# A change to a kernel

A Trainium2 kernel in Tile. Each change is traced through the code before it is run; then its result is given, and at the end why.

## The inputs

From the reference program:

~~~python
D_MODEL = 2048
BATCH = 1
SEQ = 256
DEPTH = 1
MIX_WIDTH = D_MODEL
RWKV_WIDTH = MIX_WIDTH // 2
RWKV_HEAD = 64
RWKV_HEADS = RWKV_WIDTH // RWKV_HEAD
DECAY_LORA = 64
AAA_LORA = 64
GATE_LORA = 160
RWKV_LN_EPS = 64e-5
ATT_WIDTH = MIX_WIDTH - RWKV_WIDTH
ATT_HEAD = 128
ATT_HEADS = ATT_WIDTH // ATT_HEAD
ATT_KV_HEADS = 2
IDX_HEADS = 16
IDX_HEAD = 64
TOPK_MAX = 256
Q_BLOCK = 128
ROPE_THETA = 500000.0
N_MEM = 256
CROSS_HEADS = 4
CROSS_HEAD = 128
D_FF = 4 * D_MODEL
NORM_EPS = 1e-5
RWKV_SPLITS = (RWKV_WIDTH, RWKV_WIDTH, RWKV_WIDTH, DECAY_LORA, AAA_LORA, GATE_LORA)
ATT_SPLITS = (ATT_WIDTH, ATT_KV_HEADS * ATT_HEAD, ATT_KV_HEADS * ATT_HEAD,
              IDX_HEADS * IDX_HEAD, IDX_HEAD, IDX_HEADS)
RWKV_COLS = sum(RWKV_SPLITS)
ATT_COLS = sum(ATT_SPLITS)
IN_COLS = RWKV_COLS + ATT_COLS
CHUNK = 64
N_META = 16
HEAD_DIM = 128
SB_HEADS = 8
FOX_HEADS = 8
SB_WIDTH = SB_HEADS * HEAD_DIM
FOX_WIDTH = FOX_HEADS * HEAD_DIM
MIX_WIDTH_2 = SB_WIDTH + FOX_WIDTH
def setup_inputs(seed=0):
    out = dict(first_inputs(seed))
    for name, value in second_inputs(seed + 1).items():
        if name != "x":
            out[name + "_2"] = value
    return out
def setup_inputs(seed=0):
    import zlib
    import numpy as np
    out = dict(_drawn_inputs(seed))
    spreads = {}
    factors = {'lnx_w': 3.428,
     'lnx_b': 3.432,
     'norm_cross': 7.908,
     'norm_mem': 5.568,
     'fox_q_gain_2': 5.643,
     'fox_k_gain_2': 6.148,
     'sb_out_gain_2': 8.11,
     'fox_out_gain_2': 13.262,
     'norm_ffn_2': 7.985}
    for name, (base, spread) in spreads.items():
        noise = np.random.default_rng([zlib.crc32(name.encode()), seed]).standard_normal(out[name].shape)
        drawn = base * np.exp(spread * noise) if base else spread * noise
        out[name] = jnp.asarray(drawn.astype(out[name].dtype))
    for name, factor in factors.items():
        out[name] = (out[name] * factor).astype(out[name].dtype)
    return out
~~~

## The kernel

This version passes the check below. Parts that the changes do not touch are left out, as marked.

~~~python
import math
from contextlib import ExitStack
import numpy as np
import concourse.bass as bass
import concourse.tile as tile
from concourse import mybir
F32 = mybir.dt.float32
F32R = mybir.dt.float32r
I32 = mybir.dt.int32
U32 = mybir.dt.uint32
AF = mybir.ActivationFunctionType
OP = mybir.AluOpType
AX = mybir.AxisListType
PSUM = bass.MemoryType.PSUM
S = 256
D = 2048
KT = D // 128
NMETA = 16
SP = S + NMETA
NEG = -1.0e30
MARK = -3.0e38
EXPH = math.exp(-0.5)
DFF = 8192
NKEY = 128
# ... lines 25 to 32 left out
    def rot(dh, half):
        m = np.zeros((128, 128), f)
        for o in range(128):
            i = o % dh
            if i < half:
                m[o + half, o] = -1
            elif i < 2 * half:
                m[o - half, o] = 1
        return m
# ... lines 42 to 90 left out
CA = ["bones", "cen", "id64", "r128", "r64", "gmask", "et1", "et2", "et4", "et8", "et16", "id32", "mtop",
      "cstart", "invf", "caus", "cbias"]
CB = ["sbbias", "tri", "foxbias", "hsel16"]
_A0 = 3360
W_COLS = [[(3072, 128)], [(_A0 + 2560, 64), (3328, 32), (_A0 + 2624, 16), (None, 16)], [(3200, 128)]]
_DSA = [[(_A0 + 1536 + 128 * _j, 128)] for _j in range(8)]
_DSA += [[(_A0 + 1024 + 128 * _j, 128)] for _j in range(4)]
_DSA += [[(_A0 + 128 * _j, 128)] for _j in range(8)]
KIND = [("lead", _j, 0) for _j in range(3)]
# ... lines 100 to 107 left out
NCOL_IN = len(W_COLS)
def _gather_cols(w, cols):
    out = []
    for tilecols in cols:
        for c0, n in tilecols:
            out.append(np.zeros((w.shape[0], n), w.dtype) if c0 is None else w[:, c0:c0 + n])
    return np.concatenate(out, 1)
def _blocks(w, order="cols", group=None):
    k, n = w.shape
    b = w.reshape(k // 128, 128, n // 128, 128)
    if group is None:
        b = b.transpose(2, 0, 1, 3).reshape(-1, 128, 128)
    else:
        kt = k // 128
        b = b.reshape(kt // group, group, 128, n // 128, 128).transpose(0, 3, 1, 2, 4).reshape(-1, 128, 128)
    return np.ascontiguousarray(b.reshape(-1, 8, 128, 128).transpose(0, 2, 1, 3))
def _pcol(v):
    return np.ascontiguousarray(np.asarray(v).reshape(-1, 128).T)
VEC = {}
# ... lines 127 to 129 left out
    def add(name, cols):
        VEC[name] = (sum(q.shape[1] for q in parts), cols.shape[1])
        parts.append(cols)
# ... lines 133 to 147 left out
def _tT(x):
    x = np.asarray(x)
    return np.ascontiguousarray(x.reshape(x.shape[0], KT, 128).transpose(2, 1, 0))
def _layout(inp):
# ... lines 152 to 170 left out
    o["w_up"] = _blocks(a["w_up"][0])
    o["w_down"] = _blocks(a["w_down"][0], group=16)
    o["meta"] = _tT(a["meta_tokens_2"])
    w2 = a["w_in_2"][0]
    fl = np.concatenate([w2[:, 7168:], w2[:, 7168:], np.zeros((D, 112), w2.dtype)], 1)
    qkv = w2[:, :6144].reshape(D, 2, 3, 8, 128).transpose(0, 1, 3, 2, 4).reshape(D, 6144)
    o["w_in2"] = _blocks(np.concatenate([qkv[:, :3072], fl, qkv[:, 3072:], w2[:, 6144:7168]], 1))
    o["w_out2"] = _blocks(a["w_out_2"][0])
    o["w_pq"] = _blocks(a["peer_w_query_2"][0])
    o["keys"] = np.ascontiguousarray(a["peer_sub_keys_2"][0].reshape(16, NKEY, 128).transpose(2, 0, 1))
    u = a["peer_u_2"][0].reshape(NKEY, NKEY, KT, 128)
    o["pu"] = np.ascontiguousarray(
        u.transpose(1, 3, 2, 0).reshape(NKEY, 128, 2, 8, 128).transpose(0, 2, 1, 3, 4)).reshape(2 * NKEY, 128, 8, 128)
    v = a["peer_v_2"][0].reshape(NKEY, NKEY, 2, 1024)
    o["pv"] = np.ascontiguousarray(v.transpose(1, 2, 0, 3)).reshape(2 * NKEY, 128, 8, 128)
    return o
INS = ["x", "mem", "pos", "vecs", "ident", "iota", "consts_a", "dups", "consts_b", "w_in", "lora", "gup", "w_kvc", "w_mix",
       "w_qc", "w_oc", "w_up", "w_down", "meta", "w_in2", "w_out2", "w_pq", "keys", "pu", "pv"]
EVERY1, EVERY2, EVERY3 = (6, 6, 7), 8, 6
QB = 4
RAW, PARTS = 4, 4
HS = [slice(0, 64), slice(64, 128)]
def _offsets(names):
    cc = _const_arrays()
    o, n = {}, 0
    for k in names:
        o[k] = (n, cc[k].shape[1])
        n += cc[k].shape[1]
    return o, n
class Kernel:
    def __init__(self, ctx, tc, io, out, vec):
        self.ctx, self.tc, self.nc, self.io, self.out = ctx, tc, tc.nc, io, out
        self.vec = vec
    def pool(self, name, bufs=1, ctx=None, **kw):
        return (ctx or self.ctx).enter_context(self.tc.tile_pool(name=name, bufs=bufs, **kw))
    def mm(self, out, l, r, start=True, stop=True):
        self.nc.tensor.matmul(out, l, r, start=start, stop=stop)
    def gtt(self, out, a, b, op):
        self.nc.gpsimd.tensor_tensor(out, a, b, op=op)
    def vtt(self, out, a, b, op):
        return self.nc.vector.tensor_tensor(out, a, b, op=op)
    def stt(self, out, a, s, b, op0, op1):
        return self.nc.vector.scalar_tensor_tensor(out, a, s, b, op0=op0, op1=op1)
    def ts(self, out, a, s1, s2, op0, op1=None):
        if op1 is None:
            self.nc.vector.tensor_scalar(out, a, s1, None, op0=op0)
        else:
            self.nc.vector.tensor_scalar(out, a, s1, s2, op0=op0, op1=op1)
    def act(self, out, a, f, **kw):
        self.nc.scalar.activation(out, a, f, **kw)
    def acp(self, out, a, **kw):
        return self.nc.scalar.activation(out, a, AF.Copy, **kw)
    def v(self, name, i):
        o, n = self.vec[name]
        return self.vecs[:, o + i:o + i + 1]
    def ps(self, name="ps"):
        return self.pps.tile([128, 512], F32, name=name, tag="ps")
    def half(self, ap, pin=False):
        with self.tc.high_priority():
            raw = self.praw.tile([128, 8, 128], F32, name="raw", tag="raw")
# ... lines 231 to 234 left out
            for q in range(0, 8, QB):
                h, l = (p.tile([128, QB, 128], F32R, name=n, tag=n) for p, n in ((self.phi, "whi"), (self.plo, "wlo")))
# ... lines 237 to 242 left out
    def block(w, b, n=1):
        t, o = w[b // QB], b % QB
        return t[:, o] if n == 1 else t[:, o:o + n].rearrange("p a b -> p (a b)")
    def linear(self, w, h0, ncol, nkt, xh, xl, n, evac, t0=0, c0=0, more=()):
        blk = h0 * 8
        cur = None
        for c in range(c0, c0 + ncol):
            p = self.ps("plin") if c in more else self.plin.tile([128, 512], F32, name="plin", tag="plin")
            nn = n(c) if callable(n) else n
            tt = t0(c) if callable(t0) else t0
            xs = slice(tt, tt + nn)
            for kt in range(nkt):
                if blk % 8 == 0 or cur is None:
                    cur = self.ahead.pop(0) if self.ahead else self.half(w[blk // 8])
                b = blk % 8
                hi, lo = (self.block(x, b) for x in cur)
                self.mm(p[:, :nn], hi, xh[:, kt, xs], kt == 0, False)
                self.mm(p[:, :nn], hi, xl[:, kt, xs], False, False)
                self.mm(p[:, :nn], lo, xh[:, kt, xs], False, kt == nkt - 1)
                blk += 1
                yield
            evac(c, p[:, :nn])
    def drive(self, dense, streams, every, pace=(), flush=True):
        every = every if isinstance(every, tuple) else (every,) * len(streams)
        for i, _ in enumerate(dense):
            now = [st for st, e in zip(streams, every) if i % e == e - 1 and st]
            if now:
                with ExitStack() as c:
                    for e in pace:
                        c.enter_context(self.tc.issue_after(self.last[e].ins))
                    for st in now:
                        self.step(st)
        while flush and any(streams):
            for st in streams:
                self.step(st)
    def lin(self, *a, **kw):
        for _ in self.linear(*a, **kw):
            pass
    @staticmethod
    def step(st):
        while st:
            try:
                next(st[0])
                return
            except StopIteration:
                st.pop(0)
    def split(self, hi, lo, src, scale=None):
        if scale is None:
            self.acp(hi, src)
            self.vtt(lo, src, hi.bitcast(F32), OP.subtract)
        else:
            self.acp(hi, src, scale=scale)
            self.stt(lo, src, scale, hi.bitcast(F32), OP.mult, OP.subtract)
    def rsqrt(self, y, x, scale=None, eps=None, floor=None):
        sh = list(x.shape)
        v = self.psm.tile([128, 8], F32, name="rsv", tag="rsv", bufs=4)[:sh[0], :sh[1]]
        h = self.psm.tile([128, 8], I32, name="rsh", tag="rsh", bufs=4)[:sh[0], :sh[1]]
        t = self.psm.tile([128, 8], F32, name="rst", tag="rst", bufs=4)[:sh[0], :sh[1]]
# ... lines 301 to 306 left out
        for _ in range(3):
# ... lines 308 to 310 left out
    def colsum(self, srcs, n):
        p = self.ps("pcs")
        for b in range((n + 127) // 128):
            m = min(128, n - 128 * b)
            for i, s in enumerate(srcs):
                self.mm(p[:m, b:b + 1], s[:, 128 * b:128 * b + m], self.ones[:, 0:1], i == 0, i == len(srcs) - 1)
        return p
    def bcast(self, dst, r, n, o=0):
        q = self.ps("pbc")
        for b in range((n + 127) // 128):
            m = min(128, n - 128 * b)
            self.mm(q[:, 128 * b:128 * b + m], r[:m, b:b + 1].to_broadcast([m, 128]), self.ident[:m, :m])
        self.nc.vector.tensor_copy(dst, q[:, :n])
    def small(self, name, n=2):
        return self.psm.tile([128, n], F32, name=name, tag="sm%d" % n, bufs=4)
    def run(self):
        nc, ctx = self.nc, self.ctx
        per = self.pool("per")
        self.ident = per.tile([128, 128], F32, name="ident")
        nvec = self.io["vecs"].shape[1]
        self.vecs = per.tile([128, nvec], F32, name="vecs")
        self.ones = per.tile([128, 128], F32, name="ones")
        nc.vector.memset(self.ones, 1.0)
        self.halfpi = per.tile([128, 1], F32, name="halfpi")
# ... lines 335 to 349 left out
        ts = []
# ... lines 351 to 365 left out
    def squares(self, t, acc, first, pool=False):
        if pool:
            self.gtt(t, t, t, OP.mult)
        else:
            self.act(t, t, AF.Square)
        if first:
            self.vtt(acc, t[:, 0:2], t[:, 2:4], OP.add)
        else:
            self.vtt(t[:, 0:2], t[:, 0:2], t[:, 2:4], OP.add)
            self.gtt(acc, acc, t[:, 0:2], OP.add)
    def inv_rms(self, dst, acc, eps):
        r = self.small("ldr")
        with self.tc.high_priority():
            p = self.colsum([acc[:, 0], acc[:, 1]], S)
            self.rsqrt(r, p[:, 0:2], 1.0 / D, eps)
            self.bcast(dst, r, S)
    def block1(self, c0):
# ... lines 383 to 392 left out
        ca = cp.tile([128, wid], F32, name="ca")
        C = {n: ca[:, o:o + w] for n, (o, w) in off.items()}
        self.C = C
        xh = xp.tile([128, KT, S], F32R, name="xh", tag="xh")
        xl = xp.tile([128, KT, S], F32R, name="xl", tag="xl")
        rx = ph.tile([128, S], F32, name="rx")
# ... lines 399 to 402 left out
        xacc = ph.tile([128, 2, S], F32, name="xacc")
        def xtile(q):
            tag, bufs = (("AR", 2), ("AR", 2), ("G2", 1), ("TM", 1))[q]
            return fr.tile([128, 4, S], F32, name="xq", tag=tag, bufs=bufs)
        self.load_norm(self.io["x"], "norm_mix", xh, xl, rx, 1e-5, xacc, self.io["w_in"], xtile)
        lora = fr.tile([128, 1024], F32, name="lora", tag="G1")
        gup = cp.tile([128, 1024], F32, name="gup")
        gupt = cp.tile([128, 1024], F32, name="gupt")
        th = gupt[0:64, 0:S]
        C["dup"], C["rdup"] = gupt[0:64, S:S + 128], gupt[0:64, S + 128:2 * S]
        def loads():
            for n, some in zip((2, 1, 1), (((lora, "lora", 0, 128),), ((ca, "consts_a", 0, 128),),
                                    ((gup, "gup", 0, 128), (gupt[0:64, S:2 * S], "dups", 0, 64), (gupt[64:96], "gup", 128, 160)))):
                for _ in range(n):
                    yield
                with self.tc.issue_after(self.load.ins):
                    for t, src, r0, r1 in some:
                        nc.sync.dma_start(t, self.io[src][r0:r1])
        self.gup, self.gupt = gup, gupt
        self.sga = kvp.tile([128, 8, S], F32, name="sga", tag="kv")
        self.aa = ph.tile([128, 8, S], F32, name="aa")
        self.yr = yp.tile([128, 8, S], F32, name="yr")
        pz = [cp.tile([128, S + 1], F32, name=f"pz{i}") for i in range(3)]
        for t in pz:
            nc.gpsimd.memset(t[:, 0:1], 0.0)
        def shift(c, p, dst):
            z = pz[c % 3]
            self.vtt(z[:, 1:], p, rx, OP.mult)
            d = fr.tile([128, S], F32, name="shd", tag="shd", bufs=2)
            self.gtt(d, z[:, 0:S], z[:, 1:], OP.subtract)
            return self.stt(dst, d, self.v("mu", c), z[:, 1:], OP.mult, OP.add)
        L = ph.tile([128, S], F32, name="L")
        M = ph.tile([128, S], F32, name="M")
        sM = ph.tile([128, S], F32, name="sM")
        XG = ph.tile([128, S], F32, name="XG")
# ... lines 438 to 453 left out
        def evac(c, p):
            kind, g, q = KIND[c]
            if kind == "dsa":
                self.dsa_evac(g, p)
            elif kind == "rwkv":
                w, j = divmod(q, 2)
                if q == 0:
                    hold(("y", g - 2))
                    cur["AR"] = fr.tile([128, 2, 2, S], F32, name="AR", tag="AR", bufs=2)
                if j == 0 and w:
                    hold(("kv", g - 1))
                    cur["KV"[w - 1]] = fr.tile([128, 2, S], F32, name="KV"[w - 1], tag="KV"[w - 1])
                shift(c, p, cur["AR"][:, j, 1] if w == 0 else cur["KV"[w - 1]][:, j])
                if q == 5:
                    rs.append(self.rwkv_group(g, cur["AR"], cur["K"], cur["V"], fr))
            elif g == 0:
                self.first = shift(c, p, L)
                self.act(th, L[0:64], AF.Tanh)
                ds.append(loads())
                ds.append(low_rank())
                ds.append(self.tables())
            elif g == 1:
                shift(c, p, M)
                self.act(sM[64:96], M[64:96], AF.Sigmoid)
                ds.append(self.dsa_ki())
            else:
                shift(c, p, XG)
                self.act(XG, XG, AF.Sigmoid)
        def hold(what):
            while what[1] >= 0 and what not in self.ready:
                self.step(rs)
# ... lines 485 to 487 left out
        def dense():
            yield from self.linear(self.io["w_in"], 0, NCOL_IN, KT, xh, xl, S, evac, more=(2,))
            rm = ph.tile([128, S], F32, name="rm")
            kv = self.kv = kvp.tile([128, 8, S], F32, name="kv", tag="kv")
            def tile(q):
                t = self.praw.tile([128, 4, S], F32, name="xq", tag="raw")
                nc.sync.dma_start(t, self.io["mem"][:, 4 * q:4 * q + 4])
                return t
# ... lines 496 to 502 left out
            def kv_evac(c, p):
                self.acp(kv[:, c], p)
                if c < 4:
                    self.squares(tile(c), xacc, c == 0)
# ... lines 507 to 512 left out
    def inv_sqrt(self, r, x, t):
        self.act(r, x, AF.Ln)
        self.act(r, r, AF.Exp, scale=-0.5)
        self.act(t, r, AF.Square)
        self.stt(t, t, -0.5, x, OP.mult, OP.mult)
        self.stt(r, t, 1.5, r, OP.add, OP.mult)
    def rwkv_group(self, g, AR, K, V, fr):
        nc, C = self.nc, self.C
        def tl(nm, shape=(128, 2, S), tag=None, bufs=1):
            return fr.tile(list(shape), F32, name=nm, tag=tag or nm, bufs=bufs)
        def flat(t):
            return t.rearrange("p j t -> p (j t)")
        def c4(t):
            return t.rearrange("p (c t) -> p c t", t=64)
        R = AR[:, :, 1]
# ... lines 528 to 548 left out
        TM = tl("TM", [128, 4, 2, 2, 128])
        def tokens(w, src):
            p = self.ps("ptm")
            for tb in range(2):
                for j in range(2):
                    o = 256 * tb + 128 * j
                    nc.tensor.transpose(p[:, o:o + 128], src[:, j, 128 * tb:128 * tb + 128], self.ident)
            self.acp(TM[:, w].rearrange("p b j f -> p (b j f)"), p)
# ... lines 557 to 580 left out
        B = a
# ... lines 582 to 585 left out
        def tm(w, cc, tb, j, hh):
            return TM[64 * cc:64 * cc + 64, w, tb, j, 64 * hh:64 * hh + 64]
        units = [(hh, tb, j) for hh in range(2) for tb in range(2) for j in range(2)]
        def tcol(tb, cc):
            return slice(128 * tb + 64 * cc, 128 * tb + 64 * cc + 64)
# ... lines 591 to 612 left out
        def bc8(n):
            return C[n][:, None, :].to_broadcast(s32)
        def f32v(t):
            return t.rearrange("p u t -> p (u t)")
        def v32(p):
            return p[:, 0:256].rearrange("p (u t) -> p u t", u=8)
        def mm32(out, l, r):
            for u in range(8):
                for i in range(4):
                    s = slice(32 * i, 32 * i + 32)
                    self.nc.tensor.matmul(out[s, 32 * u:32 * u + 32], l[s, u], r[s, u], start=True, stop=True,
                                          tile_position=(32 * i, 32 * i))
# ... lines 625 to 627 left out
        def v8(p):
            return p.rearrange("p (u t) -> p u t", u=8)
        AKV = tl("AKV", [128, 8, 64])
        def akv():
            pak = self.ps("pak")
            for u, (hh, tb, j) in enumerate(units):
                for cc in range(2):
                    self.mm(pak[HS[cc], 64 * u:64 * u + 64], G2[HS[cc], u, 0:64], tm(3, cc, tb, j, hh))
            self.acp(AKV, v8(pak))
        beside = [lambda: gram(G2, K), lambda: None, lambda: tokens(0, AR[:, :, 0]), lambda: tokens(1, B),
                  lambda: tokens(2, K), akv, lambda: None, lambda: None]
        for b in (2, 4, 8, 16):
# ... lines 640 to 645 left out
            X = tl("X", s32)
# ... lines 647 to 655 left out
        F = tl("F", [128, 8, 64])
# ... lines 657 to 665 left out
        X = tl("X", s32)
# ... lines 667 to 684 left out
        Q = tl("Q", [128, 8, 64])
        self.acp(Q, v8(pq))
        PT = tl("PT", [128, 2, 4, 64])
        pp = [self.ps("pp"), self.ps("pp")]
        for u, (hh, tb, j) in enumerate(units):
# ... lines 690 to 703 left out
        ST = tl("ST", [128, 4, 2, 64])
        MT = tl("MT", [128, 2, 2, 64])
        pr = [self.ps("pr"), self.ps("pr")]
        def v2(p, o):
            return p[:, 128 * o:128 * o + 128].rearrange("p (j t) -> p j t", j=2)
# ... lines 709 to 750 left out
        for tb in range(2):
# ... lines 752 to 793 left out
    def dsa_begin(self, ctx, yp, ph, rx):
        nc, C = self.nc, self.C
        dp = self.dp = self.pool("dp", 1, ctx)
        self.rx = rx
        self.tab = dp.tile([128, 4, S], F32, name="tab")
        self.qq = yp.tile([128, 8, S], F32, name="qq", tag="qq")
        self.dk = dp.tile([128, 2, S], F32, name="dk")
        self.dvm = dp.tile([128, 2, 2, 128], F32, name="dvm")
        self.ki = dp.tile([128, S], F32, name="ki")
        self.mb = dp.tile([128, 384], F32, name="mb")
        self.wi = dp.tile([128, 2, 16], F32, name="wi")
    def tables(self):
        nc, C, fr = self.nc, self.C, self.fr
        posi = fr.tile([128, S], I32, name="posi", tag="rt", bufs=2)
        nc.sync.dma_start(posi, self.io["pos"].to_broadcast([128, S]))
        posf = fr.tile([128, S], F32, name="posf", tag="rt", bufs=2)
# ... lines 810 to 816 left out
        for d in range(2):
            w = fr.tile([128, 2, S], F32, name="ang", tag="tmp", bufs=2)
# ... lines 819 to 829 left out
    def dsa_ki(self):
# ... lines 831 to 838 left out
        t = fr.tile([128, S], F32, name="rt", tag="rt", bufs=2)
# ... lines 840 to 843 left out
        for tb in range(2):
# ... lines 845 to 848 left out
    def rope(self, dst, rot, d):
        q = self.ps("prt")
        self.mm(q[:, 0:S], self.C[rot], dst)
        t = self.fr.tile([128, S], F32, name="rt", tag="rt", bufs=2)
        self.vtt(t, q[:, 0:S], self.tab[:, 2 * d + 1], OP.mult)
        self.gtt(dst, dst, self.tab[:, 2 * d], OP.mult)
        self.gtt(dst, dst, t, OP.add)
    def dsa_evac(self, c, p):
        fr, (d0, d1) = self.fr, self.ds
        if c < 8:
            if c == 0:
                self.sc = fr.tile([128, 384], F32, name="sc", tag="sc")
# ... lines 861 to 867 left out
        elif c < 12:
            t = fr.tile([128, S], F32, name="dv", tag="dv", bufs=2)
# ... lines 870 to 874 left out
    def dsa_rope(self, t):
        yield
        self.rope(t, "r128", 0)
    def dsa_v(self, j, t):
        yield
        q = self.ps("pdv")
        for b in range(2):
            self.nc.tensor.transpose(q[:, 128 * b:128 * b + 128], t[:, 128 * b:128 * b + 128], self.ident)
        self.acp(self.dvm[:, :, j], q[:, 0:256].rearrange("p (b d) -> p b d", b=2))
    def dsa_index(self, c):
# ... lines 885 to 888 left out
        for hh in range(2):
# ... lines 890 to 894 left out
            r = fr.tile([128, 384], F32, name="rl", tag="rl", bufs=2)
# ... lines 896 to 902 left out
    def dsa_topk(self):
        C, nc = self.C, self.nc
        sc = self.sc
        m8 = self.dp.tile([128, 2, 8], F32, name="m8")
# ... lines 907 to 918 left out
    def dsa_head(self, h):
# ... lines 920 to 929 left out
        z = fr.tile([128, 384], F32, name="z", tag="rl", bufs=2)
        st = self.small("dst", 8)
        for tb, sl in ((0, slice(0, 128)), (1, slice(128, 384))):
# ... lines 933 to 935 left out
        for tb, sl in ((0, slice(0, 128)), (1, slice(128, 384))):
            self.act(z[:, sl], z[:, sl], AF.Exp, scale=scale, bias=st[:, 2 + tb:3 + tb], accum_out=st[:, 4 + tb:5 + tb])
        nc.vector.reciprocal(st[:, 6:8], st[:, 4:6])
        for tb, sl in ((0, slice(0, 128)), (1, slice(128, 384))):
# ... lines 940 to 944 left out
        w = fr.tile([128, 384], F32, name="pT", tag="pT", bufs=2)
# ... lines 946 to 951 left out
    def norm_tile(self, k, src, gain, xh, xl, acc, pool):
        self.split(xh, xl, src, self.v(gain, k))
        self.sq_acc(acc, src, k == 0, pool)
    def sq_acc(self, acc, src, first, pool):
        if first:
            self.gtt(acc, src, src, OP.mult)
        else:
            t = pool.tile([128, S], F32, name="sqt", tag="sqt", bufs=2)
            self.gtt(t, src, src, OP.mult)
            self.gtt(acc, acc, t, OP.add)
    def rstd(self, acc, dst, eps, dim=D):
        p = self.colsum([acc], S)
        r = self.small("rr")
        self.rsqrt(r, p[:, 0:2], 1.0 / dim, eps)
        self.bcast(dst, r, S)
        return r
    def pair(self, pool):
        return pool.tile([128, KT, SP], F32R, name="ph", tag="ph"), pool.tile([128, KT, SP], F32R, name="pl", tag="pl")
    def block1_rest(self, top, kvp, xstack, ctx, xp, xh, xl):
# ... lines 971 to 976 left out
        h = self.h = hp.tile([128, KT, S], F32, name="h")
# ... lines 978 to 985 left out
        acc = wk.tile([128, S], F32, name="acc1", tag="acc", bufs=2)
        def mix(c, p):
            self.vtt(h[:, c], p, h[:, c], OP.add)
            self.norm_tile(c, h[:, c], "norm_cross", cxh[:, c, 0:S], cxl[:, c, 0:S], acc, wk)
        self.lin(self.io["w_mix"], 0, KT, KT, xh, xl, S, mix)
        xstack.close()
        rc = wk.tile([128, S], F32, name="rc", tag="rc", bufs=2)
# ... lines 993 to 1001 left out
    def cross(self, cp, cxh, cxl, rc):
# ... lines 1003 to 1005 left out
        vm = cp.tile([128, 2, 4, 128], F32, name="vm")
# ... lines 1007 to 1011 left out
        qc = cp.tile([128, 4, S], F32, name="qc")
        oh, ol = cp.tile([128, 4, S], F32R, name="oh"), cp.tile([128, 4, S], F32R, name="ol")
        todo = [[] for _ in range(4)]
        def query(c, p):
            self.vtt(qc[:, c], p, rc, OP.mult)
            todo[c].append(head(c))
        def head(c):
# ... lines 1019 to 1023 left out
            z = cp.tile([128, 2, S], F32, name="z", tag="z", bufs=4)
# ... lines 1025 to 1039 left out
            w = cp.tile([128, 2, S], F32, name="pT", tag="pT", bufs=3)
# ... lines 1041 to 1049 left out
        acc = wk.tile([128, S], F32, name="acc2", tag="acc", bufs=2)
        def out(c, p):
            self.vtt(h[:, c], p, h[:, c], OP.add)
            self.norm_tile(c, h[:, c], "norm_mlp", self.mxh[:, c, 0:S], self.mxl[:, c, 0:S], acc, wk)
        first = [self.plin.tile([128, 512], F32, name="plin", tag="plin") for _ in range(2)] + [self.ps("pc"), self.ps("pc")]
        w = [self.half(self.io["w_oc"][i]) for i in range(2)]
        def part(c, k):
            hi, lo = (self.block(x, 4 * (c % 2) + k) for x in w[c // 2])
            p = first[c][:, 0:S]
            self.mm(p, hi, oh[:, k], k == 0, False)
            self.mm(p, hi, ol[:, k], False, False)
            self.mm(p, lo, oh[:, k], False, k == 3)
        def stages():
            for st in todo:
                self.step(st)
# ... lines 1065 to 1076 left out
        self.rm = wk.tile([128, S], F32, name="rmlp", tag="rc", bufs=2)
        self.rstd(acc, self.rm, 1e-5)
    def mlp(self, up):
        nc, h, wk = self.nc, self.h, self.wk
        U = {}
        g12 = wk.tile([128, KT], F32, name="g12")
# ... lines 1083 to 1086 left out
        acc1 = wk.tile([128, S], F32, name="acc3", tag="acc", bufs=2)
        acc2 = wk.tile([128, S], F32, name="acc4", tag="acc", bufs=2)
        def up_cols(g, c0, n):
            if c0 == 0:
                U[g] = (up.tile([128, 16, S], F32R, name="uh", tag="uh", bufs=2),
                        up.tile([128, 16, S], F32R, name="ul", tag="ul", bufs=2))
            def evac(c, p):
                t = up.tile([128, S], F32, name="ut", tag="ut", bufs=3)
                self.vtt(t, p, self.rm, OP.mult)
                s = up.tile([128, S], F32, name="us", tag="us", bufs=3)
                self.act(s, t, AF.Relu)
                self.gtt(s, s, t, OP.mult)
                self.split(U[g][0][:, c], U[g][1][:, c], s)
            self.lin(self.io["w_up"], 32 * g + 2 * c0, n, KT, self.mxh, self.mxl, S, evac, c0=c0)
        def down(g):
            def evac(c, p):
                self.vtt(h[:, c], p, h[:, c], OP.add)
                if g == 3:
                    self.sq_acc(acc1, h[:, c], c == 0, up)
                    self.acp(h[:, c], h[:, c], scale=self.v("norm_final", c))
                    self.sq_acc(acc2, h[:, c], c == 0, up)
                    self.split(self.bxh[:, c, NMETA:], self.bxl[:, c, NMETA:], h[:, c], self.v("norm_mix_2", c))
            self.lin(self.io["w_down"], 32 * g, KT, 16, U[g][0], U[g][1], S, evac)
        up_cols(0, 0, 16)
# ... lines 1111 to 1124 left out
        r1b = wk.tile([128, S], F32, name="r1b", tag="rc", bufs=2)
        self.bcast(r1b, r1, S)
        for c in range(KT):
            self.gtt(h[:, c], h[:, c], r1b, OP.mult)
    def meta_tokens(self):
        nc, wk = self.nc, self.wk
        r12 = self.r12 = wk.tile([128, SP], F32, name="r12")
        mt = wk.tile([128, KT, NMETA], F32, name="mt", tag="mt")
        nc.sync.dma_start(mt, self.io["meta"])
        msq = wk.tile([128, KT, NMETA], F32, name="msq", tag="msq")
        self.gtt(msq, mt, mt, OP.mult)
        p = self.ps("pcs")
        for k in range(KT):
# ... lines 1138 to 1146 left out
    def block2(self):
# ... lines 1148 to 1154 left out
        ca = cb.tile([128, wid], F32, name="cbt")
        nc.sync.dma_start(ca, self.io["consts_b"])
        C = self.C = {n: ca[:, o:o + w] for n, (o, w) in off.items()}
        bxh, bxl, r12 = self.bxh, self.bxl, self.r12
        rs = wk.tile([128, S], F32, name="r12s", tag="rc", bufs=2)
# ... lines 1160 to 1162 left out
        sb = mp.tile([128, 8, S], F32, name="sb")
        fo = mp.tile([128, 8, S], F32, name="fo")
        gt = mp.tile([128, 8, S], F32, name="gt")
        yh, yl = self.pair(self.pool("xxb", 1, mx, side="right"))
        acc_sb = wk.tile([128, S], F32, name="accsb", tag="acc", bufs=2)
        acc_fo = wk.tile([128, S], F32, name="accfo", tag="acc", bufs=2)
        s0, s1 = [], []
        NB = [(0, 128), (128, 128), (256, 16)]
        X16 = b2.tile([16, SP], F32, name="X16")
        B16 = b2.tile([16, SP], F32, name="B16")
        ready = set()
        def after(*what):
            yield
            while not ready.issuperset(what):
                yield
        def forget(p):
            x = X16
            e = b2.tile([16, SP], F32, name="fe", tag="fe", bufs=1)
# ... lines 1181 to 1191 left out
        def values(t):
            vm = b2.tile([128, 3, 128], F32, name="vm", tag="vm", bufs=3)
            q = self.ps("pvt")
            for i, (o, n) in enumerate(NB):
                nc.tensor.transpose(q[:n, 128 * i:128 * i + 128], t[:, o:o + n], self.ident)
            self.acp(vm[:, 0:2], q[:, 0:256].rearrange("p (b d) -> p b d", b=2))
            self.acp(vm[:16, 2], q[:16, 256:384])
            return vm
        def stick(hd, q_, k_, v_):
# ... lines 1201 to 1207 left out
            z = b2.tile([128, 416], F32, name="z", tag="z", bufs=2)
            self.vtt(z, q[:, 0:416], C["sbbias"], OP.add)
            e = b2.tile([128, 416], F32, name="e", tag="e", bufs=2)
# ... lines 1211 to 1234 left out
        def fox(hd, q_, k_, v_):
            sq = b2.tile([128, S + SP], F32, name="fsq", tag="fsq", bufs=2)
# ... lines 1237 to 1256 left out
            A16 = b2.tile([16, S], F32, name="A16", tag="A16", bufs=2)
# ... lines 1258 to 1260 left out
            z = b2.tile([128, 528], F32, name="fz", tag="fz", bufs=2)
# ... lines 1262 to 1280 left out
            w = b2.tile([128, 640], F32, name="fw", tag="fw", bufs=2)
# ... lines 1282 to 1293 left out
        def merge(acc, src, gain, o, name):
# ... lines 1295 to 1299 left out
            rb = wk.tile([128, S], F32, name="rmg", tag="rc", bufs=2)
# ... lines 1301 to 1313 left out
        def evac(c, p):
            if c == 24:
                forget(p)
            elif c < 49:
                hd, w = divmod(c - (c > 24), 3)
                nn, n0 = ((S, NMETA), (SP, 0), (SP, 0))[w]
                t = cur[w] = b2.tile([128, nn], F32, name="qkv"[w] + "_", tag="qkv"[w], bufs=3)
                self.vtt(t, p, rs if c < 24 and w == 0 else r12[:, n0:], OP.mult)
                if w == 2:
                    st = (s0, s1)[hd % 2]
                    st.append((stick if hd < 8 else fox)(hd % 8, cur[0], cur[1], t))
                    if hd == 7:
                        s2.append(merge(acc_sb, sb, "sb_out_gain_2", 0, "s"))
                    elif hd == 15:
                        s2.append(merge(acc_fo, fo, "fox_out_gain_2", 8, "f"))
            else:
                self.vtt(gt[:, c - 49], p, r12[:, NMETA:], OP.mult)
                ready.add(("g", c - 49))
        s2 = []
        def ntok(c):
            return S if c > 48 or (c != 24 and (c - (c > 24)) % 3 == 0) else SP
# ... lines 1335 to 1338 left out
        acc = wk.tile([128, S], F32, name="acc5", tag="acc", bufs=2)
        self.pxh, self.pxl = self.pair(self.xa)
        def out(c, p):
            self.vtt(h[:, c], p, h[:, c], OP.add)
            self.norm_tile(c, h[:, c], "norm_ffn_2", self.pxh[:, c, 0:S], self.pxl[:, c, 0:S], acc, wk)
        self.lin(self.io["w_out2"], 0, KT, KT, yh, yl, S, out)
        self.rf = self.xa.tile([128, S], F32, name="rf")
# ... lines 1346 to 1348 left out
        with ExitStack() as c:
            tp = self.pool("tp", 1, c)
            for tb in range(2):
                for q in range(4):
                    p = self.ps("pht")
                    for k in range(4):
                        nc.tensor.transpose(p[:, 128 * k:128 * k + 128],
                                            h[:, 4 * q + k, 128 * tb:128 * tb + 128], self.ident)
                    t = tp.tile([128, 512], F32, name="ht", tag="ht", bufs=2)
                    self.acp(t, p)
                    nc.sync.dma_start(self.hd[tb][:, 512 * q:512 * q + 512], t)
        self.hstack.close()
    def experts_in(self):
        nc = self.nc
        es = ExitStack()
        sp = self.sp = self.pool("sp", 1, es)
        ap = self.pool("ap", 1, es)
        rf = self.rf
        self.iota = self.ones
        nc.sync.dma_start(self.iota, self.io["iota"])
        self.TI, self.TJ = (sp.tile([128, S], F32, name=n) for n in ("TI", "TJ"))
        self.TG = [x[:, :, S:SP] for x in (self.pxh, self.pxl)]
        def slot(name):
            return ap.tile([128, 32, S], F32, name=name, tag="A", bufs=4)
        s1, s2, s3 = (slot(n).rearrange("p c t -> p (c t)") for n in ("s1", "s2", "s3"))
        qx = s1[:, 0:4096].rearrange("p (c t) -> p c t", t=S)
        scv = s1[:, 4096:8192].rearrange("p (b c n) -> p b c n", b=2, n=NKEY)
        keys = s2[:, 0:2048].rearrange("p (c n) -> p c n", n=NKEY)
        nc.sync.dma_start(keys, self.io["keys"])
        pq = {}
        def query(c, p):
            self.vtt(qx[:, c], p, rf, OP.mult)
            if c % 4 == 0:
                pq[0], pq[1] = self.ps("psc"), self.ps("psc")
            for tb in range(2):
                self.mm(pq[tb][:, 128 * (c % 4):128 * (c % 4) + 128], qx[:, c, 128 * tb:128 * tb + 128], keys[:, c])
                if c % 4 == 3:
                    self.acp(scv[:, tb, c - 3:c + 1], pq[tb].rearrange("p (c n) -> p c n", c=4))
        self.lin(self.io["w_pq"], 0, KT, KT, self.pxh, self.pxl, S, query)
        A = self.A = {}
        built = self.built = [0]
        def expert(c, p):
            k, i = divmod(c, 32)
            if k not in A:
                A[k] = slot(f"A{k}")
            n = built[0]
            t = sp.tile([128, S], F32, name="et", tag="et", bufs=2)
            self.vtt(t, p, rf, OP.mult)
            if n < S:
                self.act(A[k][:, i, n:], t[:, n:], AF.Gelu)
            if n:
                self.act(t[:, :n], t[:, :n], AF.Gelu)
                self.gtt(A[k][:, i, :n], t[:, :n], A[k][:, i, :n], OP.mult)
            self.ndone = c + 1
        self.ndone = 0
        self.drive(self.linear(self.io["pu"], 0, NKEY, KT, self.pxh, self.pxl, S, expert),
                   [[self.choose(0, scv[:, 0], s2[:, 2048:4096], s2[:, 4096:8192]),
                     self.choose(1, scv[:, 1], s3[:, 2048:4096], s3[:, 4096:8192]), self.gates(slot)]], EVERY3, (1,))
        self.rstack.close()
        return es
    def gates(self, slot):
        nc, sp, A, iota = self.nc, self.sp, self.A, self.iota
        for k in range(4):
            if k not in A:
                A[k] = slot(f"A{k}")
        n = 2
        def add(o, p):
            g = sp.tile([128, n, 128], F32, name="G", tag="G", bufs=1)
            self.acp(g, p[:, :, 0])
            self.vtt(g, g, p[:, :, 1], OP.add)
            g = g.rearrange("p t j -> p j t")
            for k in range(4):
                d = min(max(self.ndone - 32 * k, 0), 32)
                a = A[k][:, :, o:o + n]
                if d:
                    self.gtt(a[:, :d], a[:, :d], g[:, 32 * k:32 * k + d], OP.mult)
                if d < 32:
                    nc.gpsimd.tensor_copy(a[:, d:], g[:, 32 * k + d:32 * k + 32])
            self.built[0] = o + n
        old = None
        tg = [x.bitcast(F32) for x in self.TG]
        for t0 in range(0, S, n):
            yield
            Pt = sp.tile([128, n, 128], F32R, name="Pt", tag="Pt", bufs=2)
            Qt = [sp.tile([128, 2, 128], F32R, name="Qt", tag="Qt", bufs=3) for _ in range(n)]
            for t in range(n):
                o = slice(t0 + t, t0 + t + 1)
                self.ts(Pt[:, t], iota, self.TI[:, o], None, OP.is_equal)
                a, b = divmod(t0 + t, 16)
                for i in range(2):
                    self.ts(Qt[t][:, i], iota, self.TJ[:, o], tg[i][:, a, b:b + 1], OP.is_equal, OP.mult)
            yield
            p = self.ps("pG").rearrange("p (t i j) -> p t i j", t=n, i=2)
            for t in range(n):
                self.mm(p[:, t], Pt[:, t], Qt[t])
            if old:
                add(*old)
            old = (t0, p)
        yield
        add(*old)
    def choose(self, tb, sc, buf, big):
        nc = self.nc
        pos = [0]
        def tk(n):
            pos[0] += n
            return buf[:, pos[0] - n:pos[0]]
        v16 = tk(256).rearrange("p (c k) -> p c k", k=16)
        i16 = tk(256).bitcast(U32).rearrange("p (c k) -> p c k", k=16)
        for c in range(16):
            yield
            for r in range(2):
                o = slice(8 * r, 8 * r + 8)
                nc.vector.max(v16[:, c, o], sc[:, c])
                nc.vector.max_index(i16[:, c, o], v16[:, c, o], sc[:, c])
                if r == 0:
# ... lines 1464 to 1466 left out
        nc.vector.tensor_copy(i16f, i16)
        vp = v16.rearrange("p (h w) k -> p h w k", w=2)
        ip = i16f.rearrange("p (h w) k -> p h w k", w=2)
        cand = big[:, 0:2048].rearrange("p (h a b) -> p h a b", a=16, b=16)
        eq = big[:, 2048:4096].rearrange("p (h a b) -> p h a b", a=16, b=16)
        sh = [128, 8, 16, 16]
        self.gtt(cand, vp[:, :, 0, :, None].to_broadcast(sh), vp[:, :, 1, None, :].to_broadcast(sh), OP.add)
        bv = tk(128).rearrange("p (h k) -> p h k", k=16)
        bj = tk(128).bitcast(U32).rearrange("p (h k) -> p h k", k=16)
# ... lines 1476 to 1485 left out
        for w in range(2):
            yield
            s = tk(128).bitcast(U32).rearrange("p (h k) -> p h k", k=16)
            if w == 0:
                self.ts(s, bj, 4, None, OP.logical_shift_right)
            else:
                self.ts(s, bj, 15, None, OP.bitwise_and)
            sf = tk(128).rearrange("p (h k) -> p h k", k=16)
            nc.vector.tensor_copy(sf, s)
            self.vtt(eq, sf[:, :, :, None].to_broadcast(sh), self.iota[:, None, None, 0:16].to_broadcast(sh), OP.is_equal)
            yield
            self.gtt(eq, eq, ip[:, :, w, None, :].to_broadcast(sh), OP.mult)
            yield
            x = tk(128)
            nc.vector.tensor_reduce(x.rearrange("p (h k) -> p h k", k=16), eq, axis=AX.X, op=OP.add)
            out.append(x)
        yield
        g = tk(128).rearrange("p (h k) -> p h k", k=16)
        self.vtt(g, bv, bv[:, :, 0:1].to_broadcast([128, 8, 16]), OP.subtract)
        self.act(g, g, AF.Exp)
        sm = tk(16)
        nc.vector.tensor_reduce(sm[:, 0:8], g, axis=AX.X, op=OP.add)
        nc.vector.reciprocal(sm[:, 8:16], sm[:, 0:8])
        self.vtt(g, g, sm[:, 8:16][:, :, None].to_broadcast([128, 8, 16]), OP.mult)
        out.append(g.rearrange("p h k -> p (h k)"))
        yield
        p = self.ps("ptk")
        for i, x in enumerate(out):
            nc.tensor.transpose(p[:, 128 * i:128 * i + 128], x, self.ident)
        ts = slice(128 * tb, 128 * tb + 128)
        for i, t in enumerate((self.TI, self.TJ)):
            self.acp(t[:, ts], p[:, 128 * i:128 * i + 128])
        o = slice(8 * tb, 8 * tb + 8)
        self.split(self.TG[0][:, o], self.TG[1][:, o], p[:, 256:384].rearrange("p (a b) -> p a b", b=16))
    def experts_out(self, es):
        nc, A = self.nc, self.A
        with ExitStack() as c:
            vp = self.pool("vp", 2, c)
            op = self.pool("op", 1, c)
            acc = self.pool("acc", 1, c, space=PSUM)
            P = [[acc.tile([128, 512], F32, name=f"o{b}{d}") for d in range(4)] for b in range(2)]
            for j in range(NKEY):
                w = A[j // 32][:, j % 32]
                with self.tc.high_priority():
                    wh, wl = vp.tile([128, S], F32R, name="wh"), vp.tile([128, S], F32R, name="wl")
                    self.split(wh, wl, w)
                for hf in range(2):
                    hi, lo = self.half(self.io["pv"][2 * j + hf])
                    first, last = j == 0, j == NKEY - 1
                    for d in range(2):
                        for b in range(2):
                            ts = slice(128 * b, 128 * b + 128)
                            for l, r, st, en in ((wh, hi, first, False), (wh, lo, False, False), (wl, hi, False, last)):
                                self.mm(P[b][2 * hf + d], l[:, ts], self.block(r, 4 * d, 4), st, en)
            res = op.tile([128, 2, D], F32, name="res")
            nc.sync.dma_start(res, self.hd.rearrange("b p d -> p b d"))
            for b in range(2):
                for d in range(4):
                    r = res[:, b, 512 * d:512 * d + 512]
                    self.vtt(r, P[b][d], r, OP.add)
                    nc.sync.dma_start(self.out[128 * b:128 * b + 128, 512 * d:512 * d + 512], r)
        es.close()
def kernel(**inputs):
# ... lines 1549 to 1553 left out
    for name in INS:
        a = np.ascontiguousarray(lay[name])
        arrays[f"in_{name}_dram"] = a
        io[name] = nc.dram_tensor(f"in_{name}_dram", a.shape, mybir.dt.from_np(a.dtype), kind="ExternalInput").ap()
    out = nc.dram_tensor("out_0_dram", (S, D), F32, kind="ExternalOutput").ap()
# ... lines 1559 to 1564 left out
~~~

## The check

Each version is built for the chip and then run in the instruction-level simulator with its race detector on. The run must end, and the outputs must be finite and agree with the reference within bounds. A version can fail by a data race, a semaphore race, a deadlock, NaN or inf, wrong values, a read of memory that it has not written, or a refusal by the build. The simulator fills memory that was never written with NaN and refuses most reads of bytes that still belong to an earlier tile. Tile gives a tile its slot at its first write; tiles of one tag take their slots in the order in which the code first writes them, while other ready work may be reordered; a deadlock over slots is found when the kernel is built.

## Change 1, to the kernel above

~~~diff
--- before.py
+++ after.py
@@ -187,6 +187,7 @@
 INS = ["x", "mem", "pos", "vecs", "ident", "iota", "consts_a", "dups", "consts_b", "w_in", "lora", "gup", "w_kvc", "w_mix",
        "w_qc", "w_oc", "w_up", "w_down", "meta", "w_in2", "w_out2", "w_pq", "keys", "pu", "pv"]
 EVERY1, EVERY2, EVERY3 = (6, 6, 7), 8, 6
+ZW = 512
 QB = 4
 RAW, PARTS = 4, 4
 HS = [slice(0, 64), slice(64, 128)]
@@ -1097,6 +1098,7 @@
                 self.act(s, t, AF.Relu)
                 self.gtt(s, s, t, OP.mult)
                 self.split(U[g][0][:, c], U[g][1][:, c], s)
+                self.zeros(1)
             self.lin(self.io["w_up"], 32 * g + 2 * c0, n, KT, self.mxh, self.mxl, S, evac, c0=c0)
         def down(g):
             def evac(c, p):
@@ -1107,6 +1109,17 @@
                     self.sq_acc(acc2, h[:, c], c == 0, up)
                     self.split(self.bxh[:, c, NMETA:], self.bxl[:, c, NMETA:], h[:, c], self.v("norm_mix_2", c))
             self.lin(self.io["w_down"], 32 * g, KT, 16, U[g][0], U[g][1], S, evac)
+        self.gd = self.tc.dram_tile([NKEY * NKEY * S, 1], F32, name="gd")
+        zero = up.tile([128, ZW], F32, name="zero")
+        nc.vector.memset(zero, 0.0)
+        zrows = self.gd.rearrange("(n p f) o -> n p (f o)", p=128, f=ZW)
+        self.nzero = 0
+        def zeros(n):
+            for _ in range(n):
+                if self.nzero < zrows.shape[0]:
+                    self.tc.keep_in_program_order(nc.sync.dma_start(zrows[self.nzero], zero))
+                    self.nzero += 1
+        self.zeros = zeros
         up_cols(0, 0, 16)
         for g in range(4):
             if g < 3:
@@ -1366,8 +1379,14 @@
         rf = self.rf
         self.iota = self.ones
         nc.sync.dma_start(self.iota, self.io["iota"])
-        self.TI, self.TJ = (sp.tile([128, S], F32, name=n) for n in ("TI", "TJ"))
-        self.TG = [x[:, :, S:SP] for x in (self.pxh, self.pxl)]
+        self.EI = [sp.tile([128, 128], U32, name=f"EI{b}") for b in range(2)]
+        self.GT = [sp.tile([128, 128], F32, name=f"GT{b}") for b in range(2)]
+        t = sp.tile([128, 128], F32, name="dg")
+        self.tokc = sp.tile([128, 2], F32, name="tokc")
+        self.vtt(t, self.ident, self.iota, OP.mult)
+        nc.vector.tensor_reduce(self.tokc[:, 0:1], t, axis=AX.X, op=OP.add)
+        self.ts(self.tokc[:, 1:2], self.tokc[:, 0:1], 128.0, None, OP.add)
+        self.chosen = set()
         def slot(name):
             return ap.tile([128, 32, S], F32, name=name, tag="A", bufs=4)
         s1, s2, s3 = (slot(n).rearrange("p c t -> p (c t)") for n in ("s1", "s2", "s3"))
@@ -1386,66 +1405,39 @@
                     self.acp(scv[:, tb, c - 3:c + 1], pq[tb].rearrange("p (c n) -> p c n", c=4))
         self.lin(self.io["w_pq"], 0, KT, KT, self.pxh, self.pxl, S, query)
         A = self.A = {}
-        built = self.built = [0]
         def expert(c, p):
             k, i = divmod(c, 32)
             if k not in A:
                 A[k] = slot(f"A{k}")
-            n = built[0]
-            t = sp.tile([128, S], F32, name="et", tag="et", bufs=2)
+            t = sp.tile([128, S], F32, name="et", tag="et", bufs=3)
             self.vtt(t, p, rf, OP.mult)
-            if n < S:
-                self.act(A[k][:, i, n:], t[:, n:], AF.Gelu)
-            if n:
-                self.act(t[:, :n], t[:, :n], AF.Gelu)
-                self.gtt(A[k][:, i, :n], t[:, :n], A[k][:, i, :n], OP.mult)
-            self.ndone = c + 1
-        self.ndone = 0
+            self.act(A[k][:, i], t, AF.Gelu)
         self.drive(self.linear(self.io["pu"], 0, NKEY, KT, self.pxh, self.pxl, S, expert),
                    [[self.choose(0, scv[:, 0], s2[:, 2048:4096], s2[:, 4096:8192]),
-                     self.choose(1, scv[:, 1], s3[:, 2048:4096], s3[:, 4096:8192]), self.gates(slot)]], EVERY3, (1,))
+                     self.choose(1, scv[:, 1], s3[:, 2048:4096], s3[:, 4096:8192])], [self.scatter()]], EVERY3, (1,))
         self.rstack.close()
         return es
-    def gates(self, slot):
-        nc, sp, A, iota = self.nc, self.sp, self.A, self.iota
-        for k in range(4):
-            if k not in A:
-                A[k] = slot(f"A{k}")
-        n = 2
-        def add(o, p):
-            g = sp.tile([128, n, 128], F32, name="G", tag="G", bufs=1)
-            self.acp(g, p[:, :, 0])
-            self.vtt(g, g, p[:, :, 1], OP.add)
-            g = g.rearrange("p t j -> p j t")
-            for k in range(4):
-                d = min(max(self.ndone - 32 * k, 0), 32)
-                a = A[k][:, :, o:o + n]
-                if d:
-                    self.gtt(a[:, :d], a[:, :d], g[:, 32 * k:32 * k + d], OP.mult)
-                if d < 32:
-                    nc.gpsimd.tensor_copy(a[:, d:], g[:, 32 * k + d:32 * k + 32])
-            self.built[0] = o + n
-        old = None
-        tg = [x.bitcast(F32) for x in self.TG]
-        for t0 in range(0, S, n):
-            yield
-            Pt = sp.tile([128, n, 128], F32R, name="Pt", tag="Pt", bufs=2)
-            Qt = [sp.tile([128, 2, 128], F32R, name="Qt", tag="Qt", bufs=3) for _ in range(n)]
-            for t in range(n):
-                o = slice(t0 + t, t0 + t + 1)
-                self.ts(Pt[:, t], iota, self.TI[:, o], None, OP.is_equal)
-                a, b = divmod(t0 + t, 16)
-                for i in range(2):
-                    self.ts(Qt[t][:, i], iota, self.TJ[:, o], tg[i][:, a, b:b + 1], OP.is_equal, OP.mult)
-            yield
-            p = self.ps("pG").rearrange("p (t i j) -> p t i j", t=n, i=2)
-            for t in range(n):
-                self.mm(p[:, t], Pt[:, t], Qt[t])
-            if old:
-                add(*old)
-            old = (t0, p)
-        yield
-        add(*old)
+    def scatter(self):
+        sync = mybir.DependencyInfo(mybir.DependencyClass.Sync, mybir.DependencyReason.DATA)
+        order = mybir.DependencyInfo(mybir.DependencyClass.NoSync, mybir.DependencyReason.DATA)
+        done = []
+        for tb in range(2):
+            while tb not in self.chosen:
+                yield
+            for s in range(128):
+                yield
+                i = self.nc.gpsimd.indirect_dma_start(
+                    self.gd, bass.IndirectOffsetOnAxis(self.EI[tb][:, s:s + 1], 0), self.GT[tb][:, s:s + 1], None)
+                h = s // 16
+                if len(done) > 1:
+                    self.tc.add_manual_dep(i.ins, done[-2].ins.name, order, reason="one head after the other")
+                self.tc.declare_no_dep(i.ins, group=f"gates{tb}{h}", reason="no two pairs of a head are equal")
+                self.tc.add_to_no_dep_group(f"gates{tb}{h}", i.ins)
+                if s % 16 < 2:
+                    for x in done[16 * (8 * tb + h) - 16:16 * (8 * tb + h)] if done else ():
+                        self.tc.add_manual_dep(i.ins, x.ins.name, sync, reason="equal pairs of another head")
+                done.append(i)
+        self.scattered = done[-16:]
     def choose(self, tb, sc, buf, big):
         nc = self.nc
         pos = [0]
@@ -1507,16 +1499,24 @@
         nc.vector.tensor_reduce(sm[:, 0:8], g, axis=AX.X, op=OP.add)
         nc.vector.reciprocal(sm[:, 8:16], sm[:, 0:8])
         self.vtt(g, g, sm[:, 8:16][:, :, None].to_broadcast([128, 8, 16]), OP.mult)
-        out.append(g.rearrange("p h k -> p (h k)"))
-        yield
-        p = self.ps("ptk")
-        for i, x in enumerate(out):
-            nc.tensor.transpose(p[:, 128 * i:128 * i + 128], x, self.ident)
-        ts = slice(128 * tb, 128 * tb + 128)
-        for i, t in enumerate((self.TI, self.TJ)):
-            self.acp(t[:, ts], p[:, 128 * i:128 * i + 128])
-        o = slice(8 * tb, 8 * tb + 8)
-        self.split(self.TG[0][:, o], self.TG[1][:, o], p[:, 256:384].rearrange("p (a b) -> p a b", b=16))
+        g = g.rearrange("p h k -> p (h k)")
+        e = out[0]
+        self.stt(e, out[0], 128.0, out[1], OP.mult, OP.add)
+        yield
+        n = 16
+        sh = [128, n, 128]
+        m = [big[:, 2048 * i:2048 * i + 2048].rearrange("p (a b) -> p a b", b=128) for i in range(2)]
+        for q in range(128 // n):
+            same = m[q % 2]
+            self.vtt(same, e[:, n * q:n * q + n, None].to_broadcast(sh), e[:, None, :].to_broadcast(sh), OP.is_equal)
+            yield
+            self.gtt(same, same, g[:, None, :].to_broadcast(sh), OP.mult)
+            yield
+            nc.vector.tensor_reduce(self.GT[tb][:, n * q:n * q + n], same, axis=AX.X, op=OP.add)
+        yield
+        self.ts(e, e, float(S), self.tokc[:, tb:tb + 1], OP.mult, OP.add)
+        nc.vector.tensor_copy(self.EI[tb], e)
+        self.chosen.add(tb)
     def experts_out(self, es):
         nc, A = self.nc, self.A
         with ExitStack() as c:
@@ -1524,9 +1524,13 @@
             op = self.pool("op", 1, c)
             acc = self.pool("acc", 1, c, space=PSUM)
             P = [[acc.tile([128, 512], F32, name=f"o{b}{d}") for d in range(4)] for b in range(2)]
+            table = self.gd.rearrange("(i j t) o -> i j (t o)", j=NKEY, t=S)
             for j in range(NKEY):
                 w = A[j // 32][:, j % 32]
                 with self.tc.high_priority():
+                    g = vp.tile([128, S], F32, name="g", tag="g", bufs=4)
+                    nc.sync.dma_start(g, table[:, j])
+                    self.gtt(w, w, g, OP.mult)
                     wh, wl = vp.tile([128, S], F32R, name="wh"), vp.tile([128, S], F32R, name="wl")
                     self.split(wh, wl, w)
                 for hf in range(2):
~~~

### Trace

1. Hunks in order.
- `ZW = 512`: width of the zero tile.
- `up_cols` evac: `self.zeros(1)` once per column.
- `mlp`: DRAM tile `gd` [128·128·256, 1] fp32, SBUF tile `zero` [128,512] in pool `up`, view `zrows`, sync DMAs.
- `experts_in`: `TI`, `TJ`, `TG` go; `EI` (U32), `GT`, `dg`, `tokc`, `chosen` come.
- `expert`: Gelu straight into `A[k][:, i]`; tag `et` gets 3 bufs.
- `drive`: two streams, `EVERY3` an int, `pace=(1,)`.
- `gates` is replaced by `scatter`: 256 indirect DMAs into `gd` with manual and removed dependencies.
- `choose` tail: `e`, duplicate sums in `big`, writes of `GT`, `EI`.
- `experts_out`: loads `g` from `table[:, j]`, multiplies `w` on GpSimd.

The code of `self.last`, the rest of `mlp`, parts of `choose` and the builder's `declare_no_dep` are left out.

2. Is all of `gd` zeroed? `gd` has 4,194,304 elements; one row of `zrows` is 128·512 = 65,536, so 64 rows. `U[g]` holds 16 columns, `down(g)` runs for g = 0..3, and DFF/128 = 64, so the evac runs 64 times: `nzero` goes 0, 1, ..., 63. `self.zeros = zeros` precedes `up_cols(0, 0, 16)`, and the memset of `zero` precedes the first DMA. Coverage is exact. The extra SBUF is 2 KiB a partition; the total cannot be formed.

3. Token index. `ident * iota` summed along the free axis gives the diagonal; `gates` used `iota` as the column index, so `tokc[p,0] = p` and `tokc[p,1] = p + 128`. The `iota` DMA comes first in the code.

4. Index layout. The old matmul took `Pt` (one-hot of `TI` = `out[0]`) as lhsT, so partition = i = `out[0]`, column j = `out[1]`. The new index is (128·i + j)·256 + token, which matches `"(i j t) o -> i j (t o)"`. The largest is 16383·256 + 255 = 4,194,303, inside `gd` and below 2^24, so exact in fp32. `table[:, j]` is [128, 256] with 1 KiB runs, matching `w`.

5. Values. `GT[tb][p, s]` sums `g` over all slots with equal `e`, so duplicate pairs write equal values and a plain overwrite is right in any order. `m[0]`, `m[1]` reuse `cand` and `eq` after their last reads; q = 0 writes columns 0:16, q = 7 columns 112:128. `e` is rescaled only after the last `is_equal`. Within one DMA the 128 indices differ by token, which meets the unique-index rule of the Trainium skill, "DMA: Bandwidth & Descriptors". All GpSimd compute operands are in SBUF.

6. Slots of tag `A` (4). `s1`, `s2` hold two; `A0` takes the third at c = 0 and `s3` the fourth at its first write in `choose(1)`; `A1` at c = 32 needs a release. `choose` no longer uses TensorE or `ps`, and with one step per 6 of 16 trips a column, 32 columns give about 85 steps. `s1` is last read in the 16-step max loop of `choose(1)`; `s2` is free when `choose(0)` ends, roughly 55 steps in. `A2` comes at step 170 and `A3` at 256, after both streams end. No cycle follows. The flush loop ends, since `chosen.add(tb)` is reached.

7. Which scatters can write the same bytes? Heads of one token may pick the same pair: 128 picks among 16,384 pairs per token give about 7168/16384 ≈ 0.44 cross-head matches a token, about 110 over 256 tokens, in heads of any distance. These writes need an order by completion.

8. The manual edges by hand, tb = 0. s = 0: `done` is empty, no edge. s = 1: slice `done[-16:0]` is empty. s = 2..15: a NoSync edge to `done[-2]`. s = 16, 17: Sync edges to `done[0:16]`. s = 18: NoSync to s = 16; s = 19: NoSync to s = 17. All are issued from the GpSimd queue, so s = 18 issues after s = 16, which issued only after the wait for head 0's completion. The skill page says the semaphore wait happens on the issuing sequencer before dispatch, so the even chain and the odd chain both start after head 0 has landed. Head 2 (s = 32, 33) waits for `done[16:32]`, and head 0 is covered through the chain. For tb = 1, h = 0 the slice is `done[112:128]`; the last is `done[224:240]`. Heads are serialised; inside a head the 16 pairs differ and the tokens differ, so no bytes are shared.

9. Does the group name remove the cross-head order? The groups are per (tb, h), so only same-head pairs are released; step 8's Sync edges, which join different heads, stand.

10. Zero fill against scatter. Each scatter names all of `gd`. The first, s = 0, joins an empty group, so its tracked write-after-write edges go to the zero DMAs. s = 1 is released from s = 0 and has no manual edge at all (`len(done) > 1` is false, slice empty). Is s = 1 ordered after the fill? If tracking keeps only the last writer, its one edge is dropped. A second path exists: s = 1 reads `EI[0]`, which descends from `h` after the whole MLP, but that chain does not contain the completion of the fill DMAs by any printed line. One candidate is the release of `zero` with pool `up`, which waits for its readers, the fill DMAs; later tiles that reuse those bytes inherit that wait. Whether `EI` descends from such a tile is not printed. The question stays partly open, with the tracked edge the likelier closure.

11. Table reads against the scatter. `self.scattered = done[-16:]` is stored, and no printed line of `experts_out` uses it. `nc.sync.dma_start(g, table[:, j])` runs on the sync queue and carries only the tracked read-after-write edge. The last head has 16 unordered writers, s = 112..127 of tb = 1, each of which may write any j. The skill page says completion is not FIFO per issuing engine and that nothing orders DMAs across the 16 engines. Tile tracks dependencies by access history, and the 16 writers all name the whole of `gd`; a reader must be ordered after each. The guess is that history-based tracking still orders the read after all 16, with the edges among them declared away. No line declares the loads free of the scatters. Earlier heads are covered by step 8. The unused name is a warning sign, but the printed lines remove no edge of this read.

12. `w` is written by Gelu, multiplied in place once per j, then split; tag `g` has 4 bufs of 1 KiB in `vp`, after `rstack` closes. The removed `gates` took only `pG` and its own tiles with it.

13. Weighing. Indices, values, coverage and slots close. No fault is certain from the printed lines. The riskiest access is the `table[:, j]` load against the last 16 scatters, closed by the tracked dependency on `gd`; next is s = 1 against the fill. A data race is the likeliest failure if either edge is lost; the forecast is a pass.

Verdict before the run: it passes the check (chance of passing: 57 in 100).

### Result

The version passed the check.

## Why change 1 passed

A near version failed with a data race:

~~~text
RaceCondition: Single-core race (core 0)
WRITE(gd_9608) without proper synchronization with prior op WRITE(gd_9608) that updates DMASW7_49 to 64, but this WRITE only waited on DMASW7_49 >= 48. Both are SDMA packets (numbered per (queue, engine) ring, over the whole run, in the order their producers registered them): prior is packet #31 on SWDGE queue 0 (qPoolDynamic) engine 6; current is packet #37 on SWDGE queue 0 (qPoolDynamic) engine 6: same ring (engine 6), but no packet from #31 up to (not including) #37 carries DMB or WB, and a bit on the later packet itself orders nothing before it. Remedy: DMB or WB on the earlier packet (or  [cut]
[cut]
~~~

From that version to this one:

~~~diff
--- before.py
+++ after.py
@@ -1419,4 +1419,7 @@
         return es
     def scatter(self):
+        sync = mybir.DependencyInfo(mybir.DependencyClass.Sync, mybir.DependencyReason.DATA)
+        order = mybir.DependencyInfo(mybir.DependencyClass.NoSync, mybir.DependencyReason.DATA)
+        done = []
         for tb in range(2):
             while tb not in self.chosen:
@@ -1426,6 +1429,14 @@
                 i = self.nc.gpsimd.indirect_dma_start(
                     self.gd, bass.IndirectOffsetOnAxis(self.EI[tb][:, s:s + 1], 0), self.GT[tb][:, s:s + 1], None)
-                self.tc.declare_no_dep(i.ins, group="gates", reason="equal places get equal values")
-                self.tc.add_to_no_dep_group("gates", i.ins)
+                h = s // 16
+                if len(done) > 1:
+                    self.tc.add_manual_dep(i.ins, done[-2].ins.name, order, reason="one head after the other")
+                self.tc.declare_no_dep(i.ins, group=f"gates{tb}{h}", reason="no two pairs of a head are equal")
+                self.tc.add_to_no_dep_group(f"gates{tb}{h}", i.ins)
+                if s % 16 < 2:
+                    for x in done[16 * (8 * tb + h) - 16:16 * (8 * tb + h)] if done else ():
+                        self.tc.add_manual_dep(i.ins, x.ins.name, sync, reason="equal pairs of another head")
+                done.append(i)
+        self.scattered = done[-16:]
     def choose(self, tb, sc, buf, big):
         nc = self.nc
~~~

The weak place is the set of 256 indirect DMAs in `scatter`, which all write `gd`. Two heads of one token can pick the same pair, so two DMAs can write the same element.

The near version put every scatter in one group, `group="gates"`, because "equal places get equal values". Its message shows two `WRITE(gd_9608)` packets, #31 and #37, on one SWDGE ring, engine 6. The later one waited for 48, and the earlier one updates to 64. The message names no slots; the pair is likely two heads with an equal pair. The message and the Trainium skill, "DMA: Bandwidth & Descriptors", agree that a shared ring alone does not order two such writes. The message names a DMB or WB bit on the earlier packet as a remedy; the skill page gives the kernel author the wait on the completion semaphore.

This version narrows the group to `f"gates{tb}{h}"`, inside which addresses differ. At `s % 16 < 2`, Sync edges go to `done[16 * (8 * tb + h) - 16:16 * (8 * tb + h)]`. The NoSync edge to `done[-2]` issues the other slots of the head behind those two waits on the GpSimd queue. Heads therefore complete one after another. No run of a version with the narrow group but no manual edges is shown, so the diff does not separate the two changes. The simulator pass settles nothing about the chip.

The trace in hindsight. One clause of step 6 is false: `A2` (step 170) and `A3` (step 256) do not come after both streams end, because `scatter` needs 256 steps and starts its DMAs only when `choose(0)` has ended. Only the two `choose` generators have ended by then; `scatter` holds no slot of tag `A`, so the conclusion about slots stands.

Steps 7 and 8 decided it: cross-head matches (7,168 slot pairs a token, about 112 matches over 256 tokens) need a completion order, and the Sync slices with the `done[-2]` chain give it. The near version's race confirms the need.

The pass settles, for this simulator run, the doubts of step 10 (s = 1 against the zero fill) and step 11 (`table[:, j]` against the last 16 scatters). Both rested on a guess about dependency tracking. Step 2's 64 evacuations and step 6's count for `choose` rested on left-out lines.

To carry over. When several DMAs scatter into one DRAM tile and their dependencies are declared away, check that the released group holds only DMAs with distinct addresses, and that every other pair has a completion wait, directly or through an issue chain. Equal written values and a shared queue do not order them.
